# A change to a kernel

A Trainium2 kernel in Tile for eight cores. Each change is traced through the code before it is run; then its result is given, and at the end why.

## The inputs

From the reference program:

~~~python
D_MODEL = 1024
BATCH = 1
SEQ = 512
DEPTH = 2
CHUNK = 64
N_MIXERS = 2
N_SB_LAYERS = (DEPTH + 1) // 2
N_RG_LAYERS = DEPTH // 2
SB_HEADS = 16
SB_HEAD_DIM = D_MODEL // SB_HEADS
Q_BLOCK = 128
RG_WIDTH = D_MODEL
RG_BLOCKS = 16
RG_BLOCK_DIM = RG_WIDTH // RG_BLOCKS
RG_CONV = 4
RG_C = 8.0
D_FF = 4 * D_MODEL
EPS = 1e-6
kernel_name = 'hybrid_stickbreak_rglru_encoder'
_drawn_inputs = setup_float32
def setup_float32(seed: int = 0) -> dict:
    key = jax.random.key(0)
    ks = jax.random.split(key, 20)
    f32 = jnp.float32
    res_scale = (2.0 * DEPTH) ** -0.5
    x = jax.random.normal(ks[0], (BATCH, SEQ, D_MODEL), f32)
    norm_mix = 1.0 + 0.02 * jax.random.normal(ks[1], (DEPTH, D_MODEL), f32)
    norm_mlp = 1.0 + 0.02 * jax.random.normal(ks[2], (DEPTH, D_MODEL), f32)
    mlp_w1 = jax.random.normal(ks[3], (DEPTH, D_MODEL, D_FF), f32) * D_MODEL ** -0.5
    mlp_w2 = jax.random.normal(ks[4], (DEPTH, D_FF, D_MODEL), f32) * (D_FF ** -0.5 * res_scale)
    sb_w_qkv = jax.random.normal(ks[5], (N_SB_LAYERS, D_MODEL, 3 * D_MODEL), f32) * D_MODEL ** -0.5
    sb_w_o = jax.random.normal(ks[6], (N_SB_LAYERS, D_MODEL, D_MODEL), f32) * (D_MODEL ** -0.5 * res_scale)
    rg_w_in = jax.random.normal(ks[7], (N_RG_LAYERS, D_MODEL, 2 * RG_WIDTH), f32) * D_MODEL ** -0.5
    rg_conv_w = jax.random.normal(ks[8], (N_RG_LAYERS, RG_CONV, RG_WIDTH), f32) * RG_CONV ** -0.5
    rg_conv_b = 0.01 * jax.random.normal(ks[9], (N_RG_LAYERS, RG_WIDTH), f32)
    rg_w_a = jax.random.normal(ks[10], (N_RG_LAYERS, RG_BLOCKS, RG_BLOCK_DIM, RG_BLOCK_DIM), f32) * RG_BLOCK_DIM ** -0.5
    rg_b_a = 0.01 * jax.random.normal(ks[11], (N_RG_LAYERS, RG_WIDTH), f32)
    rg_w_x = jax.random.normal(ks[12], (N_RG_LAYERS, RG_BLOCKS, RG_BLOCK_DIM, RG_BLOCK_DIM), f32) * RG_BLOCK_DIM ** -0.5
    rg_b_x = 0.01 * jax.random.normal(ks[13], (N_RG_LAYERS, RG_WIDTH), f32)
    u = jax.random.uniform(ks[14], (N_RG_LAYERS, RG_WIDTH), f32, 0.9, 0.999)
    s = u ** (1.0 / RG_C)
    rg_lambda = jnp.log(s) - jnp.log1p(-s)
    rg_w_o = jax.random.normal(ks[15], (N_RG_LAYERS, RG_WIDTH, D_MODEL), f32) * (RG_WIDTH ** -0.5 * res_scale)
    norm_final = 1.0 + 0.02 * jax.random.normal(ks[16], (D_MODEL,), f32)
    return {'x': x, 'norm_mix': norm_mix, 'norm_mlp': norm_mlp, 'mlp_w1': mlp_w1, 'mlp_w2': mlp_w2,
            'sb_w_qkv': sb_w_qkv, 'sb_w_o': sb_w_o, 'rg_w_in': rg_w_in, 'rg_conv_w': rg_conv_w,
            'rg_conv_b': rg_conv_b, 'rg_w_a': rg_w_a, 'rg_b_a': rg_b_a, 'rg_w_x': rg_w_x,
            'rg_b_x': rg_b_x, 'rg_lambda': rg_lambda, 'rg_w_o': rg_w_o, 'norm_final': norm_final}
def setup_float32(seed=0):
    import zlib
    import numpy as np
    out = dict(_drawn_inputs(seed))
    spreads = {}
    factors = {'norm_mix': 4.687,
     'norm_mlp': 3.514,
     'rg_conv_b': 13.136,
     'rg_b_a': 64.0,
     'rg_b_x': 51.19,
     'norm_final': 8.1}
    for name, (base, spread) in spreads.items():
        noise = np.random.default_rng([zlib.crc32(name.encode()), seed]).standard_normal(out[name].shape)
        drawn = base * np.exp(spread * noise) if base else spread * noise
        out[name] = __import__('jax').numpy.asarray(drawn.astype(out[name].dtype))
    for name, factor in factors.items():
        out[name] = (out[name] * factor).astype(out[name].dtype)
    return out
def setup_inputs():
    return {k: jnp.asarray(v).astype(jnp.bfloat16) for k, v in setup_float32(0).items()}
~~~

## The kernel

This version passes the check below. Parts that the changes do not touch are left out, as marked.

~~~python
# ... lines 1 to 5 stand in the diff
AF = mybir.ActivationFunctionType
OP = mybir.AluOpType
EIGHT = ("core_a", "core_b", "hbm")
D = 1024
C = 128
NCH = 4
EPS = 1e-6
GELU_C = 2.0 * 0.7978845608028654
NEG = -1.0e30
BIAS = 500.0
PLAN_LOG = []
def input_shard_spec():
    return {
        "norm_mlp": (None, EIGHT),
        "mlp_w1": (None, None, EIGHT),
        "mlp_w2": (None, EIGHT, None),
        "sb_w_o": (None, None, EIGHT),
        "rg_conv_w": (None, None, EIGHT),
        "rg_conv_b": (None, EIGHT),
        "rg_w_a": (None, EIGHT, None, None),
        "rg_b_a": (None, EIGHT),
        "rg_w_x": (None, EIGHT, None, None),
        "rg_b_x": (None, EIGHT),
        "rg_lambda": (None, EIGHT),
        "rg_w_o": (None, None, EIGHT),
    }
class Slot:
    def __init__(self, kind):
        self.kind, self.idx, self.users, self.left, self.end = kind, None, [], 0, 0.0
class Op:
    def __init__(self, eng, dur, fn, deps, use, chunk, lat, tail):
        self.eng, self.dur, self.fn, self.deps, self.use = eng, dur, fn, deps, use
# ... lines 38 to 44 stand in the diff
    def __call__(self, eng, dur, fn, deps=(), use=(), lat=0.0, tail=0.0):
        o = Op(eng, dur, fn, [d for d in deps if d is not None], list(use), self.chunk, lat, tail)
        for s in o.use:
            s.users.append(o)
        self.ops.append(o)
        return o
    def at(self, t):
        o = Op(None, 0.0, None, [], [], 0, 0.0, 0.0)
        o.finish = t
        return o
    def plan(self):
        for o in self.ops:
            live = [d for d in o.deps if d.finish is None]
            o.wait = len(live)
            for d in live:
                d.succ.append(o)
            o.ready = max([d.finish for d in o.deps if d.finish is not None], default=0.0)
# ... lines 62 to 68 stand in the diff
        pipe = 0.0
        order = []
        while len(order) < len(self.ops):
            best = None
            for e in engines:
# ... lines 74 to 79 stand in the diff
                            need[s.kind] = need.get(s.kind, 0) + 1
                    ok = True
                    for kind, n in need.items():
                        if len(self.slots[kind]) < n:
                            ok = False
                            break
                        t = max(t, sorted(self.slots[kind])[n - 1][0])
                    if not ok:
                        continue
                    key = (t, -(o.level - self.bias * o.chunk))
                    if cand is None or key < cand[0]:
                        cand = (key, o, t)
                if cand is not None and (best is None or cand[2] < best[2]):
                    best = cand
            _, o, t = best
            e = o.eng
            for s in o.use:
                if s.idx is None:
                    have = sorted(self.slots[s.kind])
                    s.idx = have[0][1]
# ... lines 100 to 106 stand in the diff
                o.finish = t + o.dur + o.tail
            pool[e].remove(o)
            order.append(o)
            for s in o.use:
                s.left -= 1
                s.end = max(s.end, o.finish)
                if s.left == 0:
                    self.slots[s.kind].append((s.end + self.HOP, s.idx))
            for n in o.succ:
                n.wait -= 1
                n.ready = max(n.ready, o.finish + (0.0 if n.eng == e else self.HOP))
                if n.wait == 0:
                    pool[n.eng].append(n)
        self.span = max(o.finish for o in order)
        return sorted(order, key=lambda o: o.start)
def kernel(tc, ins, outs):
    nc = tc.nc
    V, S, P, T = nc.vector, nc.scalar, nc.gpsimd, nc.tensor
    S.preload_act_table_set("natural_log_exp_and_others")
    out = outs[0][0]
    x_in = ins["x"][0]
    pid = nc.sync.partition_id()
    own = bass.ds(pid * C, C)
    with (
        tc.sbuf_pool(name="w", bufs=1) as wp,
# ... lines 132 to 134 left out
    ):
        warm = wp.tile([128, 512], BF, name="warm")
        P.memset(warm[:], 0.0)
        ident = wp.tile([128, 128], BF, name="ident")
        negtri = wp.tile([128, 128], BF, name="negtri")
        maskT = wp.tile([128, 128], BF, name="maskT")
        negone = wp.tile([128, 128], BF, name="negone")
        onesb = wp.tile([128, 128], BF, name="onesb")
        onesd = wp.tile([128, 128], BF, name="onesd")
        blk = wp.tile([128, 128], F32, name="blk")
        epst = wp.tile([128, 1], F32, name="epst")
        V.memset(onesb[:], 1.0)
        V.memset(negone[:], -1.0)
        V.memset(onesd[:], 1.0 / (16 * D))
        V.memset(epst[:], EPS)
        P.affine_select(ident[:], onesb[:], pattern=[[1, 128]], compare_op=OP.is_equal,
                        fill=0.0, base=0, channel_multiplier=-1)
        P.affine_select(negtri[:], negone[:], pattern=[[-1, 128]], compare_op=OP.is_gt,
                        fill=0.0, base=0, channel_multiplier=1)
# ... lines 154 to 207 stand in the diff
        g0f = wp.tile([128, 8], F32, name="g0f")
# ... lines 209 to 215 stand in the diff
            return [ap.tile(shape, dt, name=f"{name}{c}") for c in range(n)]
        qp = per_chunk("qp", [128, 2, 128], BF)
        kT = per_chunk("kT", [128, 128], BF)
        vv = per_chunk("vv", [128, 128], BF)
        osd = per_chunk("osd", [128, 128], BF)
        og = per_chunk("og", [128, 8, 128], BF)
        x1 = per_chunk("x1", [128, 128], F32)
        x2 = x1
        x3 = per_chunk("x3", [128, 128], F32)
        pay = [per_chunk(f"pay{i}", [128, 128], BF) for i in range(3)]
# ... lines 226 to 232 left out
        xcb = ap.tile([128, 3 + NCH * C], F32, name="xcb")
        V.memset(xcb[:, 0:3], 0.0)
# ... lines 235 to 239 left out
        fsd = per_chunk("fsd", [128, 128], BF)
        fg = per_chunk("fg", [128, 8, 128], BF)
        for c in range(NCH):
            P.memset(qp[c][:], 0.0)
        N_ATT, N_HT, N_U, N_YB, N_RG, N_SQ, N_SUM = 2, 2, 3, 2, 2, 2, 2
# ... lines 245 to 248 left out
        hTs = ring("hT", N_HT, [128, 8, 128], BF)
# ... lines 250 to 252 left out
        g_xc = ring("g_xc", N_RG, [128, 128], F32)
        g_xb = ring("g_xb", N_RG, [128, 128], BF)
        g_arg = ring("g_arg", N_RG, [128, 3, 128], F32)
        g_s = ring("g_s", N_RG, [128, 128], F32)
        g_a = g_xc
        g_m = ring("g_m", N_RG, [128, 128], F32)
        g_i = g_s
        sqs = ring("sq", N_SQ, [128, 128], BF)
        s_4 = ring("s_4", N_SUM, [128, 4, 128], BF)
        s_2 = ring("s_2", N_SUM, [128, 2, 128], F32)
        s_y = ring("s_y", N_SUM, [128, 128], F32)
        s_s = ring("s_s", N_SUM, [128, 2], F32)
        sqd = ap.tile([128, D], BF, name="sqd")
# ... lines 266 to 275 stand in the diff
            return 75.0 + rate * n
        def pe_ns(n):
            return 0.53 * n
        with tc.collective(replica_groups=[list(range(8))], shared_outs=shared, sems=n_sems) as cc:
            used = [0]
            def exchange(dst, src, deps, use=(), big=True, **kw):
                def go():
                    sem = cc.sems[used[0]]
                    used[0] += 1
                    inc = cc.remote_dma_broadcast_einops(dst, src(), remote_sem=sem, **kw)
                    cc.wait_inc(sem, inc, acquire=[dst])
                return op("G", 350.0, go, deps, use, lat=750.0 if big else 100.0)
# ... lines 288 to 294 stand in the diff
                m = op("T", pe_ns(128), lambda: T.matmul(banks[b.idx][:, 0:128], lhsT=onesb[:], rhs=sqs[sq.idx][:], start=True, stop=True), [q], [sq, b])
                k = op("V", v_ns(128), lambda: V.tensor_copy(sss[i][c][:], banks[b.idx][0:16, 0:128]), [m], [b])
                gs = exchange(ssg[i][c][:], lambda: sss[i][c][:], [k], big=False, repeat="R p f -> S (R p) f")
                return gx, gs
            qd, kd, vd = {}, {}, {}
            def s0(c):
                o1 = op("A", a_ns(1024), lambda: S.activation(sqd[:], xt[c][:], AF.Square, accum_out=rs0[c][:, 0:1]), [load_x[c]])
                o2 = op("A", a_ns(1), lambda: S.activation(rs0[c][:, 1:2], rs0[c][:, 0:1], AF.Ln, scale=1.0 / D, bias=epst[:]), [o1])
                o3 = op("A", a_ns(1), lambda: S.activation(rs0[c][:, 1:2], rs0[c][:, 1:2], AF.Exp, scale=-0.5), [o2])
                rb = Slot("bank")
                o4 = op("T", pe_ns(512), lambda: T.matmul(banks[rb.idx][:, 0:128], lhsT=rs0[c][:, 1:2].to_broadcast([128, 128]), rhs=identf[:], start=True, stop=True), [o3], [rb])
                o5 = op("A", a_ns(128), lambda: S.copy(rsB[2][c][:], banks[rb.idx][:, 0:128]), [o4], [rb])
                hT, b0, b1 = Slot("hT"), Slot("bank"), Slot("bank")
                ht = []
                for half, b in enumerate((b0, b1)):
                    def tr(half=half, b=b):
# ... lines 311 to 317 stand in the diff
                        for k in range(4):
                            ht.append(op("A", a_ns(128), lambda k=k, b=b: S.activation(hTs[hT.idx][:, 4 + k], banks[b.idx][:, k * 128:(k + 1) * 128], AF.Copy, scale=g0f[:, 4 + k:5 + k]), [t], [b, hT]))
                bq, bk, bv = Slot("bank"), Slot("bank"), Slot("bank")
                def proj(b, t):
                    for k in range(8):
                        T.matmul(banks[b.idx][:, 0:128], lhsT=wqkv[:, t, k], rhs=hTs[hT.idx][:, k], start=(k == 0), stop=(k == 7))
                def projv():
                    for k in range(8):
                        T.matmul(banks[bv.idx][:, 0:128], lhsT=hTs[hT.idx][:, k], rhs=wqkv[:, 2, k], start=(k == 0), stop=(k == 7))
                pq = op("T", pe_ns(1024), lambda: proj(bq, 0), ht + [load_qkv[0]], [hT, bq])
                pk = op("T", pe_ns(1024), lambda: proj(bk, 1), ht + [load_qkv[1]], [hT, bk])
                pv = op("T", pe_ns(1024), projv, ht + [load_qkv[2]], [hT, bv])
                qd[c] = []
                for h_ in range(2):
                    r = slice(h_ * 64, h_ * 64 + 64)
                    qd[c].append(op("V", v_ns(128), lambda r=r, h_=h_: V.scalar_tensor_tensor(qp[c][r, h_], banks[bq.idx][r, 0:128], 0.125, rsB[2][c][r], OP.mult, OP.mult), [pq, o5], [bq]))
                kd[c] = op("V", v_ns(128), lambda: V.tensor_tensor(kT[c][:], banks[bk.idx][:, 0:128], rsB[2][c][:], OP.mult), [pk, o5], [bk])
                vd[c] = op("A", a_ns(128), lambda: S.activation(vv[c][:], banks[bv.idx][:, 0:128], AF.Copy, scale=rs0[c][:, 1:2]), [pv, o3], [bv])
            def s1(c):
                zb = [Slot("bank") for _ in range(c // 2 + 1)]
                at = Slot("att")
                def z(kb, lo=0, hi=256):
                    return banks[zb[kb // 2].idx][:, (kb % 2) * 256 + lo:(kb % 2) * 256 + hi]
                def scores(g):
                    for kb in range(2 * g, min(2 * g + 2, c + 1)):
                        T.matmul(z(kb), lhsT=kT[kb][:], rhs=qp[c][:].rearrange("p h q -> p (h q)"), start=(kb % 2 == 0), stop=(kb < c), skip_group_check=True)
                        if kb == c:
                            for h_ in range(2):
                                T.matmul(z(c, h_ * 128, h_ * 128 + 128), lhsT=ident[:], rhs=maskT[:], start=False, stop=True, skip_group_check=True)
                zs, Ls, dep = [], [], None
                for g in range(len(zb)):
# ... lines 349 to 351 left out
                    zs.append(op("T", pe_ns(n + (256 if e == c + 1 else 0)), lambda g=g: scores(g), qd[c] + [kd[kb] for kb in range(2 * g, e)], [*zb, at] if g == 0 else [zb[g]]))
                    zall = lambda g=g, n=n: banks[zb[g].idx][:, 0:n].rearrange("p (b q) -> p b q", q=256)
                    m = op("V", v_ns(n), lambda s_=s_, zall=zall: V.tensor_scalar(a_z[at.idx][:, s_], zall(), 40.0, None, OP.min), [zs[g]], [zb[g], at])
                    e1 = op("A", a_ns(n), lambda s_=s_: S.activation(a_z[at.idx][:, s_], a_z[at.idx][:, s_], AF.Exp), [m], [at])
                    e2 = op("A", a_ns(n), lambda s_=s_: S.activation(a_z[at.idx][:, s_], a_z[at.idx][:, s_], AF.Ln, bias=1.0), [e1], [at])
                    lf = op("V", v_ns(n), lambda s_=s_, zall=zall: V.tensor_tensor(a_L[at.idx][:, s_], zall(), a_z[at.idx][:, s_], OP.max), [e2], [zb[g], at])
                    lb = op("G", 80.0 + 1.1 * n, lambda s_=s_: P.tensor_copy(a_b[at.idx][:, s_], a_L[at.idx][:, s_]), [lf], [at])
                    Ls.append((lf, lb))
                def tri(kb):
                    for k2 in range(kb, c + 1):
                        T.matmul(z(kb), lhsT=(negtri if k2 == kb else negone)[:], rhs=a_b[at.idx][:, k2], start=False, stop=(k2 == c), skip_group_check=True)
                po = Slot("bank")
                wd = []
                for g in reversed(range(len(zb))):
# ... lines 366 to 369 left out
                    tr = [op("T", pe_ns(256 * (c + 1 - kb)), lambda kb=kb: tri(kb), lbs + [Ls[g][0]], [zb[g], at]) for kb in range(2 * g, e)]
                    zall = lambda g=g, n=n: banks[zb[g].idx][:, 0:n].rearrange("p (b q) -> p b q", q=256)
                    t = op("V", v_ns(n), lambda s_=s_, zall=zall: V.tensor_tensor(a_z[at.idx][:, s_], zall(), a_L[at.idx][:, s_], OP.subtract), tr, [zb[g], at])
                    wd.append((g, op("A", a_ns(n), lambda s_=s_: S.activation(a_w[at.idx][:, s_], a_z[at.idx][:, s_], AF.Exp), [t], [at])))
                first = True
                pd = None
                for g, w in wd:
                    e = min(2 * g + 2, c + 1)
                    def pv(g=g, e=e, first=first):
                        for kb in range(2 * g, e):
                            T.matmul(banks[po.idx][:, 0:256], lhsT=vv[kb][:], rhs=a_w[at.idx][:, kb], start=(first and kb == 2 * g), stop=(g == 0 and kb == e - 1))
                    pd = op("T", pe_ns((e - 2 * g) * 256), pv, [w, pd] + [vd[kb] for kb in range(2 * g, e)], [at, po])
                    first = False
                d0 = op("A", a_ns(128), lambda: S.copy(osd[c][0:64, :], banks[po.idx][0:64, 0:128]), [pd], [po])
                d1 = op("V", v_ns(128), lambda: V.tensor_copy(osd[c][64:128, :], banks[po.idx][64:128, 128:256]), [pd], [po])
                return allgather(og[c][:], osd[c][:], [d0, d1])
            def s2(c, gd):
                b = Slot("bank")
                def mm():
# ... lines 389 to 395 stand in the diff
            def hidden(l, i, c, gx):
                b, u = Slot("bank"), Slot("u")
                ud = []
                for hf in range(2):
                    def mm(hf=hf):
                        for m in (2 * hf, 2 * hf + 1):
# ... lines 402 to 408 stand in the diff
                    ud.append(op("V", v_ns(256, 0.52), lambda rt=rt, ut=ut: V.tensor_tensor(ut(), rt(), rt(), OP.mult), [r], [u]))
                return u, ud
            def s3(c, gx):
                u, ud = hidden(0, 0, c, gx)
                yb = Slot("yb")
                ev = []
                for hf in range(2):
                    b = Slot("bank")
                    def mm(hf=hf, b=b):
                        for m in range(4):
# ... lines 419 to 425 stand in the diff
                    else:
                        ev.append(op("A", a_ns(256), lambda src=src: S.copy(ybs[yb.idx][:, 4:6], src()[:, 0:2]), [d], [b, yb]))
                        ev.append(op("V", v_ns(256), lambda src=src: V.tensor_copy(ybs[yb.idx][:, 6:8], src()[:, 2:4]), [d], [b, yb]))
                return exchange(yg[0][c][:], lambda: ybs[yb.idx][:], ev, [yb], rearrange="R p S f -> S p R f")
            def row_norm(i, c, power, gs):
                b = Slot("bank")
                m = op("T", pe_ns(128), lambda: T.matmul(banks[b.idx][:, 0:128], lhsT=onesd[:], rhs=ssg[i][c][:], start=True, stop=True), [gs], [b])
                l = op("A", a_ns(128), lambda: S.activation(rsB[i][c][:], banks[b.idx][:, 0:128], AF.Ln, bias=epst[:]), [m], [b])
                return op("A", a_ns(128), lambda: S.activation(rsB[i][c][:], rsB[i][c][:], AF.Exp, scale=power), [l])
            def sum8(src, s, deps):
                o1 = op("V", v_ns(512, 0.52), lambda: V.tensor_tensor(s_4[s.idx][:], src[:, 0:4], src[:, 4:8], OP.add), deps, [s])
                o2 = op("V", v_ns(256), lambda: V.tensor_tensor(s_2[s.idx][:], s_4[s.idx][:, 0:2], s_4[s.idx][:, 2:4], OP.add), [o1], [s])
                return op("V", v_ns(128), lambda: V.tensor_tensor(s_y[s.idx][:], s_2[s.idx][:, 0], s_2[s.idx][:, 1], OP.add), [o2], [s])
            def s4(c, gy, gs, xd):
                r = row_norm(0, c, -1.0, gs)
                s = Slot("sum")
                y = sum8(yg[0][c], s, [gy])
                y = op("V", v_ns(128), lambda: V.tensor_tensor(s_y[s.idx][:], s_y[s.idx][:], rsB[0][c][:], OP.mult), [y, r], [s])
                y = op("V", v_ns(128), lambda: V.tensor_tensor(x2[c][:], x1[c][:], s_y[s.idx][:], OP.add), [y, xd], [s])
                gx, gs = publish(1, c, lambda: x2[c][:], 2, [y])
                return gx, gs, y
            conv_d, scan_d = {}, {}
            def s5(c, gx, gs):
                g, bx, bg = Slot("rg"), Slot("bank"), Slot("bank")
# ... lines 450 to 463 stand in the diff
                gn = op("V", v_ns(128), lambda: V.tensor_tensor(g_n[g.idx][:], banks[bg.idx][:, 0:128], rb[:], OP.mult), [m0, rd], [bg, g])
                bp = Slot("bank")
# ... lines 466 to 472 stand in the diff
                p3 = op("G", 260.0, lambda: P.tensor_scalar(g_arg[g.idx][:, 0], g_s[g.idx][:], -40.0, None, OP.max), [p2], [g])
                ar = [op("V", v_ns(128), lambda i=i: V.tensor_scalar(g_arg[g.idx][:, 1 + i], banks[bp.idx][:, i * 128:(i + 1) * 128], smf[:, 8 + i:9 + i], -40.0, OP.add, OP.max), [gm], [bp, g]) for i in range(2)]
                def sigm(part, dep):
                    n = 128 * (part.stop - part.start)
                    v = lambda: g_arg[g.idx][:, part]
                    o = op("A", a_ns(n), lambda: S.activation(v(), v(), AF.Exp, scale=-1.0), dep, [g])
                    o = op("A", a_ns(n), lambda: S.activation(v(), v(), AF.Ln, bias=1.0), [o], [g])
                    return op("A", a_ns(n), lambda: S.activation(v(), v(), AF.Exp, scale=-1.0), [o], [g])
                sri = sigm(slice(1, 3), ar)
                sgl = sigm(slice(0, 1), [p3])
                m = op("A", a_ns(128), lambda: S.activation(g_m[g.idx][:], g_arg[g.idx][:, 1], AF.Exp, scale=cst[:, 2:3]), [sri], [g])
                a = op("A", a_ns(128), lambda: S.activation(g_a[g.idx][:], g_arg[g.idx][:, 1], AF.Exp, scale=cst[:, 1:2]), [sri], [g])
                m = op("V", 120.0, lambda: V.tensor_scalar(g_m[g.idx][:], g_m[g.idx][:], 1.0, -1.0e-18, OP.subtract, OP.min), [m], [g])
                m = op("A", a_ns(128), lambda: S.activation(g_m[g.idx][:], g_m[g.idx][:], AF.Ln, scale=-1.0), [m], [g])
                m = op("A", a_ns(128), lambda: S.activation(g_m[g.idx][:], g_m[g.idx][:], AF.Exp, scale=0.5), [m], [g])
                ix = op("V", v_ns(128), lambda: V.tensor_tensor(g_i[g.idx][:], g_arg[g.idx][:, 2], g_xb[g.idx][:], OP.mult), [sri, p3], [g])
                gg = op("G", 400.0, lambda: P.tensor_tensor(g_n[g.idx][:], g_n[g.idx][:], g_arg[g.idx][:, 0], OP.mult), [sgl], [g])
                m = op("V", v_ns(128), lambda: V.tensor_tensor(g_m[g.idx][:], g_m[g.idx][:], g_i[g.idx][:], OP.mult), [m, ix], [g])
                sc = op("V", 320.0, lambda: V.tensor_tensor_scan(hs[c][:], g_a[g.idx][:], g_m[g.idx][:], 0.0 if c == 0 else hs[c - 1][:, C - 1:C], OP.mult, OP.add), [m, a, scan_d.get(c - 1)], [g])
                scan_d[c] = sc
                y = op("V", v_ns(128), lambda: V.tensor_tensor(rsd[c][:], hs[c][:], g_n[g.idx][:], OP.mult), [sc, gg], [g])
                return allgather(rg[c][:], rsd[c][:], [y])
            def s6(c, gr, xd):
                b = Slot("bank")
# ... lines 497 to 503 stand in the diff
                t = op("T", pe_ns(512), lambda: T.matmul(banks[bt.idx][:, 0:128], lhsT=x3[c][:], rhs=identf[:], start=True, stop=True), [x], [bt])
                t = op("A", a_ns(128), lambda: S.copy(tsd[c][:], banks[bt.idx][:, 0:128]), [t], [bt])
                gt = exchange(tg[c][:], lambda: tsd[c][:], [t], rearrange="R (S t) c -> S (t R) c", sizes=dict(t=16))
                return gx, gs, gt
            def s7(c, gx, gs):
                u, ud = hidden(1, 2, c, gx)
                bc = Slot("bank")
                r = op("T", 60.0, lambda: T.matmul(banks[bc.idx][:, 0:1], lhsT=ssg[2][c][:], rhs=onesd[:, 0:1], start=True, stop=True), [gs], [bc])
                r = op("A", a_ns(1), lambda: S.activation(rsc[c][:], banks[bc.idx][:, 0:1], AF.Ln, bias=epst[:]), [r], [bc])
                r = op("A", a_ns(1), lambda: S.activation(rsc[c][:], rsc[c][:], AF.Exp, scale=-1.0), [r])
                yb = Slot("yb")
                ev = []
                for n in range(2):
                    b = Slot("bank")
# ... lines 518 to 524 stand in the diff
                    else:
                        ev.append(op("A", a_ns(256), lambda b=b, yf=yf: S.activation(yf()[:, 512:768], banks[b.idx][:, 0:256], AF.Copy, scale=rsc[c][:]), [d, r], [b, yb]))
                        ev.append(op("V", v_ns(256), lambda b=b, yf=yf: V.tensor_scalar(yf()[:, 768:1024], banks[b.idx][:, 256:512], rsc[c][:], None, OP.mult), [d, r], [b, yb]))
                return exchange(yg[1][c][:], lambda: ybs[yb.idx][:].rearrange("p s f -> p (s f)"), ev, [yb], rearrange="R (S t) (g c) -> S (t g) R c", sizes=dict(t=16, g=8))
            def s8(c, gy, gt):
                s, b = Slot("sum"), Slot("bank")
                y = sum8(yg[1][c], s, [gy])
                y = op("V", v_ns(128), lambda: V.tensor_tensor(s_y[s.idx][:], s_y[s.idx][:], tg[c][:], OP.add), [y, gt], [s])
                q = op("A", a_ns(128), lambda: S.activation(s_2[s.idx][:, 0], s_y[s.idx][:], AF.Square, accum_out=s_s[s.idx][:, 0:1]), [y], [s])
# ... lines 534 to 557 stand in the diff
                go = s1(c)
                gx, gs, xd = s2(c, go)
                gy = s3(c, gx)
                gx, gs, xd = s4(c, gy, gs, xd)
                gr = s5(c, gx, gs)
                gx, gs, gt = s6(c, gr, xd)
                gy = s7(c, gx, gs)
                s8(c, gy, gt)
            order = op.plan()
# ... lines 567 to 572 stand in the diff
~~~

## The check

Each version is built for the chip and then run in the instruction-level simulator with its race detector on. The run must end, and the outputs must be finite and agree with the reference within bounds. A version can fail by a data race, a semaphore race, a deadlock, NaN or inf, wrong values, a read of memory that it has not written, or a refusal by the build. The simulator fills memory that was never written with NaN and refuses most reads of bytes that still belong to an earlier tile. Tile gives a tile its slot at its first write; tiles of one tag take their slots in the order in which the code first writes them, while other ready work may be reordered; a deadlock over slots is found when the kernel is built.

## Change 1, to the kernel above

~~~diff
--- before.py
+++ after.py
@@ -1,5 +1,4 @@
 import concourse.bass as bass
-import concourse.tile as tile
 from concourse import mybir
 BF = mybir.dt.bfloat16
 F32 = mybir.dt.float32
@@ -38,7 +37,7 @@
         self.chunk, self.lat, self.tail = chunk, lat, tail
         self.succ, self.wait, self.ready, self.start, self.finish, self.level = [], 0, 0.0, None, None, 0.0
 class Planner:
-    HOP = 90.0
+    HOP, ISSUE, LAND = 90.0, 1350.0, 1100.0
     def __init__(self, slots, bias):
         self.ops, self.chunk, self.bias = [], 0, bias
         self.slots = {k: [(0.0, i) for i in range(n)] for k, n in slots.items()}
@@ -62,7 +61,7 @@
             for s in o.use:
                 s.left = len(s.users)
         for o in reversed(self.ops):
-            o.level = o.dur + o.lat + o.tail + max([s.level + self.HOP for s in o.succ], default=0.0)
+            o.level = o.dur + o.lat + o.tail + (2400.0 if o.eng in "SZ" else 800.0 if o.lat else 0.0) + max([s.level + self.HOP for s in o.succ], default=0.0)
         engines = sorted({o.eng for o in self.ops})
         free = {e: 0.0 for e in engines}
         pool = {e: [o for o in self.ops if o.eng == e and o.wait == 0] for e in engines}
@@ -74,6 +73,8 @@
                 cand = None
                 for o in pool[e]:
                     t = max(free[e], o.ready)
+                    if e == "S":
+                        t = max(t, pipe - self.ISSUE)
                     need = {}
                     for s in o.use:
                         if s.idx is None:
@@ -100,7 +101,10 @@
                     self.slots[s.kind] = have[1:]
             o.start = t
             free[e] = t + o.dur
-            if o.lat:
+            if e in "SZ":
+                pipe = max(pipe, t + self.ISSUE) + o.lat
+                o.finish = pipe + self.LAND
+            elif o.lat:
                 pipe = max(pipe, t + o.dur + 300.0) + o.lat
                 o.finish = pipe + 500.0
             else:
@@ -154,54 +158,33 @@
         V.memset(maskT[:], 0.0)
         P.affine_select(maskT[:], maskT[:], pattern=[[1, 128]], compare_op=OP.is_gt,
                         fill=NEG, base=0, channel_multiplier=-1)
+        blk_i = wp.tile([128, 128], F32, name="blk_i")
+        V.memset(blk_i[:], 1.0 / D)
+        P.affine_select(blk[:].rearrange("p (t g) -> p t g", g=8), blk_i[:].rearrange("p (t g) -> p t g", g=8),
+                        pattern=[[-8, 16], [0, 8]], compare_op=OP.is_ge, fill=0.0, base=0, channel_multiplier=1)
+        P.affine_select(blk[:].rearrange("p (t g) -> p t g", g=8), blk[:].rearrange("p (t g) -> p t g", g=8),
+                        pattern=[[8, 16], [0, 8]], compare_op=OP.is_ge, fill=0.0, base=7, channel_multiplier=-1)
         identf = wp.tile([128, 128], F32, name="identf")
         P.tensor_copy(identf[:], ident[:])
         xt = [ap.tile([128, D], BF, name=f"xt{c}") for c in range(NCH)]
         wqkv = wp.tile([128, 3, 8, 128], BF, name="wqkv")
+        qkv_src = ins["sb_w_qkv"][0].rearrange("(k p) (t c) -> p t k c", p=128, t=3)
         g0 = wp.tile([128, 8], BF, name="g0")
-        qkv_src = ins["sb_w_qkv"][0].rearrange("(k p) (t c) -> p t k c", p=128, t=3)
-        nc.sync.dma_start(out=xt[0][:], in_=x_in[0:C, :])
-        nc.sync.dma_start(out=wqkv[:, 0], in_=qkv_src[:, 0, :, own])
-        nc.sync.dma_start(out=wqkv[:, 1], in_=qkv_src[:, 1, :, own])
-        nc.sync.dma_start(out=g0[:], in_=ins["norm_mix"][0].rearrange("(k p) -> p k", p=128),
-                          allow_slow_non_contiguous=True)
-        nc.sync.dma_start(out=wqkv[:, 2], in_=qkv_src[:, 2, :, own])
-        for c in range(1, NCH):
-            nc.sync.dma_start(out=xt[c][:], in_=x_in[c * C:(c + 1) * C, :])
         xo = wp.tile([128, NCH, 128], BF, name="xo")
-        nc.sync.dma_start(out=xo[:], in_=x_in.rearrange("(c p) d -> p c d", p=128)[:, :, own])
         wo = wp.tile([128, 8, 128], BF, name="wo")
-        nc.sync.dma_start(out=wo[:], in_=ins["sb_w_o"][0].rearrange("(k p) n -> p k n", p=128))
         sm = wp.tile([128, 12], BF, name="sm")
-        nc.sync.dma_start(out=sm[:, 0:2], in_=ins["norm_mlp"].rearrange("l p -> p l"), allow_slow_non_contiguous=True)
         w1 = [wp.tile([128, 8, 512], BF, name=f"w1_{l}") for l in range(2)]
         w2 = [wp.tile([128, 4, D], BF, name=f"w2_{l}") for l in range(2)]
-        def load_mlp(l):
-            src = ins["mlp_w1"][l].rearrange("(k p) n -> p k n", p=128)
-            for k in (0, 4):
-                nc.sync.dma_start(out=w1[l][:, k:k + 4], in_=src[:, k:k + 4])
-            src = ins["mlp_w2"][l].rearrange("(k p) n -> p k n", p=128)
-            for k in (0, 2):
-                nc.sync.dma_start(out=w2[l][:, k:k + 2], in_=src[:, k:k + 2])
-        load_mlp(0)
         win = wp.tile([128, 2, 8, 128], BF, name="win")
-        for t in range(2):
-            nc.sync.dma_start(out=win[:, t], in_=ins["rg_w_in"][0].rearrange("(k p) (t c) -> p t k c", p=128, t=2)[:, t, :, own])
-        nc.sync.dma_start(out=sm[:, 2:3], in_=ins["norm_mix"][1, own].unsqueeze(1), allow_slow_non_contiguous=True)
-        nc.sync.dma_start(out=sm[:, 3:7], in_=ins["rg_conv_w"][0].rearrange("t p -> p t"), allow_slow_non_contiguous=True)
-        for i, n in enumerate(("rg_conv_b", "rg_b_a", "rg_b_x", "rg_lambda")):
-            nc.sync.dma_start(out=sm[:, 7 + i:8 + i], in_=ins[n][0].unsqueeze(1), allow_slow_non_contiguous=True)
         wax = wp.tile([128, 2, 128], BF, name="wax")
+        wo2 = wp.tile([128, 8, 128], BF, name="wo2")
+        gf = wp.tile([128, 128], BF, name="gf")
         P.memset(wax[:], 0.0)
-        for i, n in enumerate(("rg_w_a", "rg_w_x")):
-            for b in range(2):
-                nc.sync.dma_start(out=wax[b * 64:(b + 1) * 64, i, b * 64:(b + 1) * 64], in_=ins[n][0, b])
-        wo2 = wp.tile([128, 8, 128], BF, name="wo2")
-        nc.sync.dma_start(out=wo2[:], in_=ins["rg_w_o"][0].rearrange("(k p) n -> p k n", p=128))
-        load_mlp(1)
-        gf = wp.tile([128, 128], BF, name="gf")
-        for t in range(16):
-            nc.sync.dma_start(out=gf[t * 8:(t + 1) * 8, :], in_=ins["norm_final"].rearrange("(g c) -> g c", g=8))
+        S.dma_start(out=xt[0][:], in_=x_in[0:C, :])
+        S.dma_start(out=g0[:], in_=ins["norm_mix"][0].rearrange("(k p) -> p k", p=128), allow_slow_non_contiguous=True)
+        S.dma_start(out=xt[1][:], in_=x_in[C:2 * C, :])
+        for t in range(3):
+            nc.sync.dma_start(out=wqkv[:, t], in_=qkv_src[:, t, :, own])
         banks = [pp.tile([128, 512], F32, name=f"bank{i}") for i in range(8)]
         for i in range(9):
             T.matmul(banks[7][:], lhsT=warm[:, 0:128], rhs=warm[:], start=True, stop=True)
@@ -209,7 +192,6 @@
         V.tensor_copy(g0f[:], g0[:])
         smf = wp.tile([128, 12], F32, name="smf")
         cst = wp.tile([128, 4], F32, name="cst")
-        blk_i = wp.tile([128, 128], F32, name="blk_i")
         def per_chunk(name, shape, dt):
             return [ap.tile(shape, dt, name=f"{name}{c}") for c in range(NCH)]
         def ring(name, n, shape, dt):
@@ -266,10 +248,34 @@
         shared = [t[:] for g in (og, *xg, *ssg, *yg, rg, tg, fg) for t in g]
         n_sems = len(shared)
         op = Planner(dict(bank=8, att=N_ATT, hT=N_HT, u=N_U, yb=N_YB, rg=N_RG, sq=N_SQ, sum=N_SUM), BIAS)
-        load_x = [op.at(t) for t in (2500.0, 8500.0, 9500.0, 10500.0)]
-        load_qkv = [op.at(t) for t in (4500.0, 6000.0, 7500.0)]
-        load_wo, load_w1, load_w2 = op.at(13000.0), (op.at(16500.0), op.at(33000.0)), (op.at(20000.0), op.at(37000.0))
-        load_win, load_wo2, load_sm = op.at(23500.0), op.at(30000.0), op.at(13000.0)
+        def load(ns, dst, src, **kw):
+            return op("S", 400.0, lambda: nc.sync.dma_start(out=dst, in_=src, **kw), lat=ns)
+        load_x = [op.at(3400.0), op.at(4400.0)]
+        load_qkv = [op.at(t) for t in (5900.0, 7300.0, 8800.0)]
+        for c in range(2, NCH):
+            load_x.append(load(794.0, xt[c][:], x_in[c * C:(c + 1) * C, :]))
+        slow = dict(allow_slow_non_contiguous=True)
+        load_xo = load(728.0, xo[:], x_in.rearrange("(c p) d -> p c d", p=128)[:, :, own])
+        src = ins["sb_w_o"][0].rearrange("(k p) n -> p k n", p=128)
+        load_wo = [load(728.0, wo[:, k:k + 4], src[:, k:k + 4]) for k in (0, 4)]
+        load_sm = [load(112.0, sm[:, 0:2], ins["norm_mlp"].rearrange("l p -> p l"), **slow),
+                   load(56.0, sm[:, 2:3], ins["norm_mix"][1, own].unsqueeze(1), **slow)]
+        load_cw = [load(224.0, sm[:, 3:7], ins["rg_conv_w"][0].rearrange("t p -> p t"), **slow)]
+        for i, n in enumerate(("rg_conv_b", "rg_b_a", "rg_b_x", "rg_lambda")):
+            load_cw.append(load(56.0, sm[:, 7 + i:8 + i], ins[n][0].unsqueeze(1), **slow))
+        load_w1, load_w2 = [], []
+        for l in range(2):
+            src = ins["mlp_w1"][l].rearrange("(k p) n -> p k n", p=128)
+            load_w1.append([load(780.0, w1[l][:, k:k + 2], src[:, k:k + 2]) for k in (0, 2, 4, 6)])
+            src = ins["mlp_w2"][l].rearrange("(k p) n -> p k n", p=128)
+            load_w2.append([load(780.0, w2[l][:, k:k + 1], src[:, k:k + 1]) for k in range(4)])
+        src = ins["rg_w_in"][0].rearrange("(k p) (t c) -> p t k c", p=128, t=2)
+        load_win = [[load(728.0, win[:, t, k:k + 4], src[:, t, k:k + 4, own]) for k in (0, 4)] for t in range(2)]
+        load_wax = [load(30.0, wax[b * 64:(b + 1) * 64, i, b * 64:(b + 1) * 64], ins[n][0, b])
+                    for i, n in enumerate(("rg_w_a", "rg_w_x")) for b in range(2)]
+        src = ins["rg_w_o"][0].rearrange("(k p) n -> p k n", p=128)
+        load_wo2 = [load(728.0, wo2[:, k:k + 4], src[:, k:k + 4]) for k in (0, 4)]
+        load_gf = [load(60.0, gf[:].rearrange("(t g) c -> t g c", g=8), ins["norm_final"].rearrange("(g c) -> g c", g=8).unsqueeze(0).to_broadcast([16, 8, 128]))]
         def a_ns(n):
             return 100.0 + 0.74 * n
         def v_ns(n, rate=1.03):
@@ -288,7 +294,7 @@
             def allgather(dst, src, deps):
                 return exchange(dst, lambda: src, deps, repeat="R p f -> S p R f")
             def publish(i, c, xsrc, g_col, deps, use=()):
-                p = op("A", a_ns(128), lambda: S.activation(pay[i][c][:], xsrc(), AF.Copy, scale=smf[:, g_col:g_col + 1]), deps, use)
+                p = op("A", a_ns(128), lambda: S.activation(pay[i][c][:], xsrc(), AF.Copy, scale=smf[:, g_col:g_col + 1]), [*deps, gains], use)
                 gx = allgather(xg[i][c][:], pay[i][c][:], [p])
                 sq, b = Slot("sq"), Slot("bank")
                 q = op("A", a_ns(128), lambda: S.activation(sqs[sq.idx][:], xsrc(), AF.Square), deps, [*use, sq])
@@ -311,7 +317,7 @@
                         for k in range(4):
                             kk = half * 4 + k
                             T.matmul(banks[b.idx][:, k * 128:(k + 1) * 128], lhsT=xt[c][:, kk * 128:(kk + 1) * 128], rhs=ident[:], start=True, stop=True)
-                    t = op("T", pe_ns(512), tr, [load_x[c]], [b])
+                    t = op("T", pe_ns(512), tr, [load_x[c]], [b, hT])
                     if half == 0:
                         ht.append(op("V", v_ns(512), lambda b=b: V.tensor_tensor(hTs[hT.idx][:, 0:4], banks[b.idx][:].rearrange("p (k t) -> p k t", k=4), g0f[:, 0:4].unsqueeze(2).to_broadcast([128, 4, 128]), OP.mult), [t], [b, hT]))
                     else:
@@ -389,7 +395,7 @@
                     for k in range(8):
                         T.matmul(banks[b.idx][:, 0:128], lhsT=wo[:, k], rhs=og[c][:, k], start=(k == 0), stop=False)
                     T.matmul(banks[b.idx][:, 0:128], lhsT=xo[:, c], rhs=ident[:], start=False, stop=True)
-                m = op("T", pe_ns(1152), mm, [gd, load_wo, load_sm], [b])
+                m = op("T", pe_ns(1152), mm, [gd, load_xo, *load_wo], [b])
                 gx, gs = publish(0, c, lambda: banks[b.idx][:, 0:128], 0, [m], [b])
                 x = op("V", v_ns(128), lambda: V.tensor_copy(x1[c][:], banks[b.idx][:, 0:128]), [m], [b])
                 return gx, gs, x
@@ -402,7 +408,7 @@
                             for k in range(8):
                                 T.matmul(banks[b.idx][:, m * 128:(m + 1) * 128], lhsT=w1[l][:, k, m * 128:(m + 1) * 128], rhs=xg[i][c][:, k],
                                          start=(k == 0), stop=(k == 7))
-                    h = op("T", pe_ns(2048), mm, [gx, load_w1[l]], [b])
+                    h = op("T", pe_ns(2048), mm, [gx, *load_w1[l]], [b, u])
                     rt = lambda hf=hf: us[u.idx][:, 2 * hf:2 * hf + 2].rearrange("p m t -> p (m t)")
                     ut = lambda hf=hf: us[u.idx][:, 2 * hf:2 * hf + 2].rearrange("p m t -> p (m t)")
                     r = op("A", a_ns(256), lambda hf=hf, rt=rt: S.activation(rt(), banks[b.idx][:, hf * 256:(hf + 1) * 256], AF.Relu), [h], [b, u])
@@ -419,7 +425,7 @@
                             mc = hf * 4 + m
                             for k in range(4):
                                 T.matmul(banks[b.idx][:, m * 128:(m + 1) * 128], lhsT=w2[0][:, k, mc * 128:(mc + 1) * 128], rhs=us[u.idx][:, k], start=(k == 0), stop=(k == 3))
-                    d = op("T", pe_ns(2048), mm, ud + [load_w2[0]], [u, b])
+                    d = op("T", pe_ns(2048), mm, ud + load_w2[0], [u, b])
                     src = lambda b=b: banks[b.idx][:].rearrange("p (m t) -> p m t", m=4)
                     if hf == 0:
                         ev.append(op("A", a_ns(512), lambda src=src: S.copy(ybs[yb.idx][:, 0:4], src()), [d], [b, yb]))
@@ -450,14 +456,14 @@
                 def mm(b, t):
                     for k in range(8):
                         T.matmul(banks[b.idx][:, 0:128], lhsT=win[:, t, k], rhs=xg[1][c][:, k], start=(k == 0), stop=(k == 7))
-                m1 = op("T", pe_ns(1024), lambda: mm(bx, 1), [gx, load_win], [bx, g])
-                m0 = op("T", pe_ns(1024), lambda: mm(bg, 0), [gx, load_win], [bg, g])
+                m1 = op("T", pe_ns(1024), lambda: mm(bx, 1), [gx, *load_win[1]], [bx, g])
+                m0 = op("T", pe_ns(1024), lambda: mm(bg, 0), [gx, *load_win[0]], [bg, g])
                 rd = row_norm(1, c, -0.5, gs)
                 rb = rsB[1][c]
                 lo = c * C
                 x0 = op("V", v_ns(128), lambda: V.tensor_tensor(xcb[:, lo + 3:lo + 3 + C], banks[bx.idx][:, 0:128], rb[:], OP.mult), [m1, rd], [bx])
                 conv_d[c] = x0
-                o = op("V", 120.0, lambda: V.tensor_scalar(g_xc[g.idx][:], xcb[:, lo:lo + C], smf[:, 3:4], smf[:, 7:8], OP.mult, OP.add), [x0], [g])
+                o = op("V", 120.0, lambda: V.tensor_scalar(g_xc[g.idx][:], xcb[:, lo:lo + C], smf[:, 3:4], smf[:, 7:8], OP.mult, OP.add), [x0, consts], [g])
                 for tap in range(1, 3):
                     o = op("V", v_ns(128), lambda tap=tap: V.scalar_tensor_tensor(g_xc[g.idx][:], xcb[:, lo + tap:lo + tap + C], smf[:, 3 + tap:4 + tap], g_xc[g.idx][:], OP.mult, OP.add), [o], [g])
                 xb = op("V", v_ns(128), lambda: V.scalar_tensor_tensor(g_xb[g.idx][:], xcb[:, lo + 3:lo + 3 + C], smf[:, 6:7], g_xc[g.idx][:], OP.mult, OP.add), [o], [g])
@@ -466,7 +472,7 @@
                 def gates():
                     for i in range(2):
                         T.matmul(banks[bp.idx][:, i * 128:(i + 1) * 128], lhsT=wax[:, i], rhs=g_xb[g.idx][:], start=True, stop=True)
-                gm = op("T", pe_ns(256), gates, [xb], [bp, g])
+                gm = op("T", pe_ns(256), gates, [xb, *load_wax], [bp, g])
                 sg = op("A", a_ns(128), lambda: S.activation(g_s[g.idx][:], g_n[g.idx][:], AF.Square), [gn], [g])
                 p1 = op("G", 260.0, lambda: P.tensor_scalar(g_s[g.idx][:], g_s[g.idx][:], 0.044715 * GELU_C, GELU_C, OP.mult, OP.add), [sg], [g])
                 p2 = op("G", 400.0, lambda: P.tensor_tensor(g_s[g.idx][:], g_s[g.idx][:], g_n[g.idx][:], OP.mult), [p1], [g])
@@ -497,7 +503,7 @@
                 def mm():
                     for k in range(8):
                         T.matmul(banks[b.idx][:, 0:128], lhsT=wo2[:, k], rhs=rg[c][:, k], start=(k == 0), stop=(k == 7))
-                m = op("T", pe_ns(1024), mm, [gr, load_wo2], [b])
+                m = op("T", pe_ns(1024), mm, [gr, *load_wo2], [b])
                 x = op("V", v_ns(128), lambda: V.tensor_tensor(x3[c][:], x2[c][:], banks[b.idx][:, 0:128], OP.add), [m, xd], [b])
                 gx, gs = publish(2, c, lambda: x3[c][:], 1, [x])
                 bt = Slot("bank")
@@ -518,7 +524,7 @@
                     def mm(n=n, b=b):
                         for k in range(4):
                             T.matmul(banks[b.idx][:], lhsT=us[u.idx][:, k], rhs=w2[1][:, k, n * 512:(n + 1) * 512], start=(k == 0), stop=(k == 3))
-                    d = op("T", pe_ns(2048), mm, ud + [load_w2[1]], [u, b])
+                    d = op("T", pe_ns(2048), mm, ud + load_w2[1], [u, b])
                     yf = lambda: ybs[yb.idx][:].rearrange("p s f -> p (s f)")
                     if n == 0:
                         ev.append(op("A", a_ns(512), lambda b=b, yf=yf: S.activation(yf()[:, 0:512], banks[b.idx][:], AF.Copy, scale=rsc[c][:]), [d, r], [b, yb]))
@@ -534,24 +540,19 @@
                 m = op("T", 60.0, lambda: T.matmul(banks[b.idx][:, 0:1], lhsT=blk[:], rhs=s_s[s.idx][:, 0:1], start=True, stop=True), [q], [b, s])
                 l = op("A", a_ns(1), lambda: S.activation(s_s[s.idx][:, 1:2], banks[b.idx][:, 0:1], AF.Ln, bias=epst[:]), [m], [b, s])
                 l = op("A", a_ns(1), lambda: S.activation(s_s[s.idx][:, 1:2], s_s[s.idx][:, 1:2], AF.Exp, scale=-0.5), [l], [s])
-                f = op("V", v_ns(128), lambda: V.scalar_tensor_tensor(fsd[c][:], s_y[s.idx][:], s_s[s.idx][:, 1:2], gf[:], OP.mult, OP.mult), [l], [s])
+                f = op("V", v_ns(128), lambda: V.scalar_tensor_tensor(fsd[c][:], s_y[s.idx][:], s_s[s.idx][:, 1:2], gf[:], OP.mult, OP.mult), [l, *load_gf], [s])
                 fd = allgather(fg[c][:], fsd[c][:], [f])
                 dst = out[c * C:(c + 1) * C, :].rearrange("(R t) (g c) -> (t g) R c", t=16, g=8)
-                op("Z", 600.0, lambda: nc.sync.dma_start(out=dst, in_=fg[c][:]), [fd], tail=2000.0)
-            def late_consts():
-                V.tensor_copy(smf[:, 0:11], sm[:, 0:11])
-                V.tensor_scalar(cst[:, 3:4], smf[:, 10:11], -1.0, 40.0, OP.mult, OP.min)
-                S.activation(cst[:, 0:1], cst[:, 3:4], AF.Exp)
-                S.activation(cst[:, 0:1], cst[:, 0:1], AF.Ln, bias=1.0)
-                V.scalar_tensor_tensor(cst[:, 0:1], smf[:, 10:11], -1.0, cst[:, 0:1], OP.mult, OP.max)
-                V.tensor_scalar(cst[:, 1:2], cst[:, 0:1], -8.0, None, OP.mult)
-                V.tensor_scalar(cst[:, 2:3], cst[:, 0:1], -16.0, None, OP.mult)
-                V.memset(blk_i[:], 1.0 / D)
-                P.affine_select(blk[:].rearrange("p (t g) -> p t g", g=8), blk_i[:].rearrange("p (t g) -> p t g", g=8),
-                                pattern=[[-8, 16], [0, 8]], compare_op=OP.is_ge, fill=0.0, base=0, channel_multiplier=1)
-                P.affine_select(blk[:].rearrange("p (t g) -> p t g", g=8), blk[:].rearrange("p (t g) -> p t g", g=8),
-                                pattern=[[8, 16], [0, 8]], compare_op=OP.is_ge, fill=0.0, base=7, channel_multiplier=-1)
-            load_sm = op("V", 1500.0, late_consts, [load_sm])
+                op("Z", 600.0, lambda: nc.sync.dma_start(out=dst, in_=fg[c][:]), [fd], lat=1456.0)
+            cop = lambda eng, fn, deps: op(eng, 150.0, fn, deps)
+            gains = cop("V", lambda: V.tensor_copy(smf[:, 0:3], sm[:, 0:3]), load_sm)
+            k1 = cop("V", lambda: V.tensor_copy(smf[:, 3:11], sm[:, 3:11]), load_cw)
+            k1 = cop("V", lambda: V.tensor_scalar(cst[:, 3:4], smf[:, 10:11], -1.0, 40.0, OP.mult, OP.min), [k1])
+            k1 = cop("A", lambda: S.activation(cst[:, 0:1], cst[:, 3:4], AF.Exp), [k1])
+            k1 = cop("A", lambda: S.activation(cst[:, 0:1], cst[:, 0:1], AF.Ln, bias=1.0), [k1])
+            k1 = cop("V", lambda: V.scalar_tensor_tensor(cst[:, 0:1], smf[:, 10:11], -1.0, cst[:, 0:1], OP.mult, OP.max), [k1])
+            k1 = cop("V", lambda: V.tensor_scalar(cst[:, 1:2], cst[:, 0:1], -8.0, None, OP.mult), [k1])
+            consts = cop("V", lambda: V.tensor_scalar(cst[:, 2:3], cst[:, 0:1], -16.0, None, OP.mult), [k1])
             for c in range(NCH):
                 op.chunk = c
                 s0(c)
@@ -567,6 +568,15 @@
             if PLAN_LOG:
                 PLAN_LOG.append(op)
             E = mybir.EngineType
-            with tc.manual_schedule(engines={E.PE, E.Activation, E.DVE, E.Pool}):
+            with tc.manual_schedule(engines={E.PE, E.Activation, E.DVE, E.Pool, E.SP}):
+                placed = []
                 for o in order:
                     o.fn()
+                    last = nc.cur_bb.bb.instructions[-1]
+                    if o.eng == "S":
+                        gate = [(f, i) for f, i in placed[-60:] if f <= o.start]
+                        if gate:
+                            tc.add_manual_dep(last, max(gate, key=lambda g: g[0])[1].name, mybir.DependencyInfo(
+                                mybir.DependencyClass.Sync, mybir.DependencyReason.DATA))
+                    elif o.eng in "TAV":
+                        placed.append((o.finish, last))
~~~

### Trace

1. Hunks in order.
 - The `tile` import goes.
 - `HOP` gains `ISSUE` and `LAND`; `level`, `t` and `finish` in `plan` get terms for "S" and "Z".
 - `blk_i`/`blk` setup moves before `identf`.
 - The up-front SP loads shrink to `wqkv`; `xt[0]`, `g0`, `xt[1]` go on the ACT queue.
 - The other loads become "S" ops (`load_x[2:]`, `load_xo` ... `load_gf`).
 - `publish` gains `gains`; `tr` gains slot `hT`; `hidden` gains slot `u`; s2, s3, s5, s6, s7 and s8 gain list deps.
 - The output store changes `tail` to `lat`.
 - `late_consts` is split into `gains` and a `k1` chain ending in `consts`.
 - SP joins `manual_schedule`, and each "S" op gets a manual dependency.

2. Does the lost import leave a live use? Printed tile creation goes through `wp.tile`, `ap.tile` and `pp.tile`, which are pool methods. No printed line uses `tile.` as a module. Lines 132 to 134 are left out, so nothing is concluded about them.

3. Can `plan` now crash? An `at` op has `eng=None` but never enters `self.ops`, so `o.eng in "SZ"` sees only strings. An "S" op has no `use`, takes the `e in "SZ"` branch, and its `finish` is numeric: for pipe 0, t=0, lat 794, pipe = 1350+794 = 2144 and finish = 3244. A second op has t >= max(400, 2144-1350=794). Progress continues, and "Z" takes the same branch.

4. Could the added slots leave `best` as `None`? The first `tr` takes one bank and `hT` together. The second finds `hT.idx` set and needs a bank only. With `N_HT` = 2, two chunks can hold six projection banks (bq, bk, bv twice), and `rb` still needs only one of eight. In `hidden`, the first `mm` takes `b` and `u` together; formerly it held `b` while the Relu waited for `u`. That shortens a hold-and-wait. A `u` is released by the two `d` matmuls, which need banks. The printed lines show no new circular hold.

5. Do late closures capture the wrong `src`? `load(ns, dst, src, **kw)` binds its own parameters at the call, so rebinding `src` in the loops is harmless.
 - `w1`: k = 0, 2, 4, 6 with two each covers 0..7.
 - `w2`: k = 0..3 covers four.
 - `wo`, `wo2` and `win`: k = 0, 4 with four each covers eight; `win` does so for t = 0 and 1, with `own` on its last dim.
 - `sm`: columns 0:2, 2:3, 3:7, then 7, 8, 9, 10. Column 11 is never copied.

6. Is every load emitted before its first reader? `s0(2)` waits on `load_x[2]`, s2 on `load_xo` and both `load_wo`, and `hidden` on four `load_w1[l]`. s3 and s7 wait on four `load_w2`; `m1` on `load_win[1]`, `m0` on `load_win[0]`, `gm` on `load_wax`, s6 on `load_wo2`, and the final `f` on `load_gf`. A consumer starts no earlier than the load's planned finish, and emission is sorted by `start`, so it follows the load in the trace. `P.memset(wax[:], 0.0)` stands in the code before the diagonal loads. Tile records RAW and WAW.

7. Constants: `gains` copies columns 0:3; `publish` reads columns 0, 1 and 2 with `gains` as a dep. `k1` copies 3:11, and the first conv op lists `consts`. The later readers of `smf[:, 8+i]` and `cst` descend from that op through `xb`, `gm`, `ar`, `sri`. Both names are assigned before the chunk loop calls s2, so the closures resolve. `blk` is now filled before all ops, from `blk_i` written by the preceding `V.memset`.

8. Can the manual dependency make a cycle? `placed` holds only already emitted "T", "A" and "V" instructions. An SP load waits on one with planned finish <= its start. Every added edge points backwards in one emitted order, as do RAW edges, so no cycle forms. The printed call gives no `reason`; whether that argument is required is not shown and is not counted.

9. DMA ordering: SP loads and stores now share an emitted order, but the data guarantee still comes from Tile's completion waits. The Trainium skill's DMA page says queue placement alone does not order DMAs. The readers in step 6 touch the very tiles loaded, so those waits exist. The ACT loads of `xt[0]`, `g0` and `xt[1]` are plain copies, legal there.

10. Operand shapes: `gf` was filled by sixteen DMAs, each to `gf[t * 8:(t + 1) * 8, :]`, with dim 0 stepping one partition. It is now `gf[:].rearrange("(t g) c -> t g c", g=8)`, one DMA of [16, 8, 128]. The SBUF side has t stepping eight partitions, g stepping one partition and c stepping elements. The source is `norm_final` as [1, 8, 128] broadcast to [16, 8, 128], legal on DRAM. Does the destination address 128 partitions?

11. The Trainium skill's DMA page on DMA bandwidth and descriptors says a non-leading SBUF dim that steps whole partitions builds and runs but mis-addresses. The partition comes from dim 0 only, and later steps run on inside that partition's row. By that rule t = 0 lands in partition 0, t = 1 in 8 and t = 15 in 120. Index g = 0 fills the 256-byte row there. g = 1 starts 128 bf16 elements later, past `gf` in that partition, and g = 7 ends 2048 bytes from the start. Partitions 1..7, 9..15 and so on get nothing. The page exempts a destination walked through a shape register, and this one is static. The other multi-partition write, `wax[b * 64:(b + 1) * 64, ...]`, keeps partitions in dim 0.

12. Who else writes `gf`? The sixteen loads are removed and no memset of it is printed. The first read is `V.scalar_tensor_tensor(fsd[c][:], s_y[...], ..., gf[:], ...)` in `s8(0)`, over all 128 partitions. With step 11's addressing, 112 of them were never written. If the two destination dims are instead merged into one of 128 partitions (8 times one row continues exactly), the write is right; no printed line shows that merge.

13. Weighing: slots, loads, constants and the gates hold in the printed lines. The broken access is the `gf` load; its overrun may also damage neighbouring bytes, but the unwritten partitions are certain under the stated rule. The expected first failure is `s8(0)` reading unwritten `gf`. The open doubt is whether the builder or simulator treats the split partition dim as a flat 128-partition write, in which case the version would pass.

Verdict before the run: it reads memory that it has not written, or goes out of bounds (chance of passing: 50 in 100).

### Result

The version read memory that it had not written, or went out of bounds.

~~~text
concourse.bass_interp.WorkerFailure: Worker process crashed during simulation: 1 (exit code 1), 7 (exit code 1), 8 (exit code 1)
Worker 1 raised ValueError: gf_151: access pattern [[1024, 16], [1, 1024]] at element offset 0, with 2-byte elements, spans bytes [0, 2048) of each partition, counted from the tensor's first byte there, but the tensor's bytes there are [0, 256). On trn2 a run past the end does not wrap into the next partition: it lands on whatever is allocated after the tensor in the same one. Keep the access inside the tensor, or allocate one tensor that covers the whole range
(The other workers' errors are in this exception's `raised`, and on stderr.)
~~~

## Trying a fix

Step 11 found it. The message's `[[1024, 16], [1, 1024]]` is the split destination of `load_gf`: dim 0 steps eight 128-element rows and 8 * 128 = 1024 elements run inside one partition, so 2048 bytes meet 256. Each write needs its consecutive partitions in dim 0.

~~~diff
--- before.py
+++ after.py
@@ -276,5 +276,5 @@
         src = ins["rg_w_o"][0].rearrange("(k p) n -> p k n", p=128)
         load_wo2 = [load(728.0, wo2[:, k:k + 4], src[:, k:k + 4]) for k in (0, 4)]
-        load_gf = [load(60.0, gf[:].rearrange("(t g) c -> t g c", g=8), ins["norm_final"].rearrange("(g c) -> g c", g=8).unsqueeze(0).to_broadcast([16, 8, 128]))]
+        load_gf = [load(60.0, gf[t * 8:(t + 1) * 8, :], ins["norm_final"].rearrange("(g c) -> g c", g=8)) for t in range(16)]
         def a_ns(n):
             return 100.0 + 0.74 * n
~~~

Sixteen planned loads each fill eight whole rows of `gf`, 16 * 8 = 128 partitions, with 256 bytes per row. `f` already takes `*load_gf`, so it is planned after all of them. The "S" ops grow by fifteen, use no slots and only point backwards through the gate, so no deadlock is expected. What remains is a fault that the crash hid in the later stages, such as a race; nothing printed points to one. Chance of passing: 86 in 100.

The patched version passed the check.

The run confirms that sixteen row-slice loads address `gf` legally and that the rest of change 1 passes with them; the patched version was not run on a chip. The patch cures the fault: each load keeps its eight partitions in dim 0, and no check is loosened. It gives up the one broadcast DMA for sixteen, all still planned "S" ops under the same `if gate:` code. No second place to mend shows in the printed lines.

## Why change 1 failed

The rule that decides the case is on the Trainium skill's page on DMA bandwidth and descriptors: an SBUF-side DMA pattern takes its partition from dim 0 only, and a run past the tensor's end stays in the same partition. Before the change the sixteen slices `gf[t * 8:(t + 1) * 8, :]` kept to it. By the same page the data would go wrong on a chip too, measured on trn2; this kernel was not run on one.

The trace in hindsight. Steps 10 to 12 decided it, and their arithmetic holds. Two phrases are false. Step 11 calls the `wax` load "the other multi-partition write", but every printed load writes many partitions; all except the folded `gf` load keep theirs in dim 0, so the conclusion stands. Step 1 says that "each "S" op gets a manual dependency", but the code adds one only under `if gate:`. The first load, planned at time 0, can have no earlier instruction that is finished by then. This does not touch step 8's argument, since the edges that are added still point backwards. One expectation fell short: step 13's "expected first failure is `s8(0)` reading unwritten `gf`" puts the stop at the reader, where the message puts it at the load's own access. The doubt in steps 12 and 13, that the dims "are instead merged into one of 128 partitions", is settled: the merge was of g and c. Steps 2 and 8 left open the unseen lines and the dependency call's missing `reason`; the patched version keeps both as they were and passes.

To carry over. Whenever the SBUF side of a DMA, source or destination, is regrouped, as when several DMAs into partition slices are folded into one, write out its access pattern. Check that only dim 0 steps partitions and that the later dims stay within the tensor's bytes in one partition. As step 11 notes, only a destination walked through a shape register may step partitions in later dims.
